# A change to a kernel

A Trainium2 kernel in raw Bass. Each change is traced through the code before it is run; then its result is given, and at the end why.

## The inputs

From the reference program:

~~~python
D_MODEL = 1024
BATCH = 1
SEQ = 256
DEPTH = 1
SC_WIDTH = D_MODEL
CONV_K = 3
GMLP_WIDTH = D_MODEL
GMLP_GROUPS = 8
GMLP_GROUP_DIM = GMLP_WIDTH // GMLP_GROUPS
CHUNK = 128
N_EXPERTS = 32
TOP_K = 4
D_FF = D_MODEL
SWIGLU_LIMIT = 7.0
SWIGLU_ALPHA = 1.702
MOE_BLOCK = 256
NORM_EPS = 1e-6
D_IN = 3 * SC_WIDTH + 2 * GMLP_WIDTH + 2 * D_MODEL
kernel_name = "hybrid_conv_gmlp_moe_adaln_trunk"
_drawn_inputs = setup_inputs
def setup_inputs(seed: int = 0) -> dict:
    key = jax.random.key(seed)
    ks = jax.random.split(key, 19)
    def nrm(k, shape, std):
        return jax.random.normal(k, shape, jnp.float32) * std
    return {
        "x": nrm(ks[0], (BATCH, SEQ, D_MODEL), 1.0),
        "c": nrm(ks[1], (BATCH, D_MODEL), 1.0),
        "w_ada": nrm(ks[2], (DEPTH, D_MODEL, 6 * D_MODEL), 0.5 * D_MODEL ** -0.5),
        "b_ada": nrm(ks[3], (DEPTH, 6 * D_MODEL), 0.1),
        "norm_mix_g": 1.0 + nrm(ks[4], (DEPTH, D_MODEL), 0.05),
        "w_in": nrm(ks[5], (DEPTH, D_MODEL, D_IN), D_MODEL ** -0.5),
        "conv_w": nrm(ks[6], (DEPTH, CONV_K, SC_WIDTH), CONV_K ** -0.5),
        "w_spatial": nrm(ks[7], (DEPTH, GMLP_GROUPS, CHUNK, CHUNK), CHUNK ** -0.5),
        "b_spatial": 1.0 + nrm(ks[8], (DEPTH, GMLP_GROUPS, CHUNK), 0.1),
        "ln_v_g": 1.0 + nrm(ks[9], (DEPTH, GMLP_WIDTH), 0.05),
        "w_out": nrm(ks[10], (DEPTH, D_MODEL, D_MODEL), D_MODEL ** -0.5),
        "norm_ffn_g": 1.0 + nrm(ks[11], (DEPTH, D_MODEL), 0.05),
        "router_w": nrm(ks[12], (DEPTH, D_MODEL, N_EXPERTS), D_MODEL ** -0.5),
        "router_b": nrm(ks[13], (DEPTH, N_EXPERTS), 0.01),
        "w_gate_up": nrm(ks[14], (DEPTH, N_EXPERTS, D_MODEL, 2 * D_FF), D_MODEL ** -0.5),
        "b_gate_up": nrm(ks[15], (DEPTH, N_EXPERTS, 2 * D_FF), 0.02),
        "w_down": nrm(ks[16], (DEPTH, N_EXPERTS, D_FF, D_MODEL), D_FF ** -0.5),
        "b_down": nrm(ks[17], (DEPTH, N_EXPERTS, D_MODEL), 0.02),
        "final_norm_g": 1.0 + nrm(ks[18], (D_MODEL,), 0.05),
    }
def setup_inputs(seed=0):
    import zlib
    import numpy as np
    out = dict(_drawn_inputs(seed))
    spreads = {}
    factors = {'b_spatial': 3.601, 'ln_v_g': 6.097, 'router_b': 11.754, 'b_gate_up': 8.0, 'b_down': 8.0}
    for name, (base, spread) in spreads.items():
        noise = np.random.default_rng([zlib.crc32(name.encode()), seed]).standard_normal(out[name].shape)
        drawn = base * np.exp(spread * noise) if base else spread * noise
        out[name] = __import__('jax').numpy.asarray(drawn.astype(out[name].dtype))
    for name, factor in factors.items():
        out[name] = (out[name] * factor).astype(out[name].dtype)
    return out
~~~

## The kernel

This version passes the check below. Parts that the changes do not touch are left out, as marked.

~~~python
import concourse.bass as bass
from concourse import mybir
from contextlib import ExitStack
def hybrid_trunk(nc, x_in, c_in, w_ada, b_ada, norm_mix_g, w_in, conv_w, w_spatial, b_spatial, ln_v_g,
                 w_out, norm_ffn_g, router_w, router_b, w_gate_up, b_gate_up, w_down, b_down,
                 final_norm_g, out):
    f32r = mybir.dt.float32r
    f32, i32, u32, bf16 = mybir.dt.float32, mybir.dt.int32, mybir.dt.uint32, mybir.dt.bfloat16
    ALU, ACT, AX = mybir.AluOpType, mybir.ActivationFunctionType, mybir.AxisListType
    ds = bass.ds
    P = 128
    DEPTH, D, D_IN = w_in.shape
    T = x_in.shape[1]
    E = router_w.shape[2]
    FF = w_down.shape[2]
    NG = w_spatial.shape[1]
    TOP_K = 4
    LIMIT, ALPHA, EPS = 7.0, 1.702, 1e-6
    TA = T // P
    KT = D // P
    HALF = 512
    NH = D // HALF
    CAP = 32
    MAXR = T // CAP
    NQ = P // CAP
    QC = D // NQ
    KQ = QC // P
    ALL_ROUNDS = T * TOP_K // CAP + E
    QW = HALF // P
    assert DEPTH == 1 and T == 2 * P and D == 2 * HALF and FF == D and NG == KT and E == 32
    SC_X, SC_B, SC_C, U_, V_, GATE_A, GATE_B = range(7)
# ... lines 32 to 39 left out
    PARTS = 2
# ... lines 41 to 66 left out
    with ctx:
        def sb(name, shape, dt=f32):
            return ctx.enter_context(nc.sbuf_tensor(name, shape, dt))
        def sem(name):
            return ctx.enter_context(nc.semaphore(name))
# ... lines 72 to 88 left out
        hT = trio[:, 0, :].rearrange("p (k t) -> p k t", t=T)
        x_sb = trio[:, 2, :].rearrange("p (a n) -> p a n", a=TA)
        HV = sb("HV", [P, TA, D])
        mod = sb("mod", [P, 3, HALF])
        EW = sb("EW", [P, 3 * HALF])
        b_gu = sb("b_gu", [P, HALF])
        ident = sb("ident", [P, P])
        iota = sb("iota", [P, CAP])
        pos = sb("pos", [P, TA, E])
        wts = sb("wts", [P, TA, E])
        cols = sb("cols", [P, 8 * KT])
        stat = sb("stat", [P, 56])
# ... lines 101 to 111 left out
        rw = late[:, 3 * P:3 * P + KT * E].rearrange("p (k e) -> p k e", k=KT)
        cond = late[:, 5 * P:5 * P + KT * 32].rearrange("p (k r) -> p k r", k=KT)
        stack = late[:, 7 * P:7 * P + E]
        rb = late[:, 7 * P + E:7 * P + 2 * E]
        cT = late[:, 7 * P + 2 * E:7 * P + 2 * E + KT]
        shm = late[:, 7 * P + 2 * E + KT:7 * P + 2 * E + 2 * KT]
# ... lines 118 to 120 left out
        junk = [tmp[:, D:2 * D], tmp[:, 2 * D:3 * D]]
        hf = tmp[:, D:3 * D].rearrange("p (k t) -> p k t", t=T)
        rows = EW[0:8 * KT, HALF:HALF + P]
        row_sum = stat[:, 2:3]
# ... lines 125 to 146 stand in the diff
        key, key_turned, ahead, rank_row, hit_id, hit_more = [order_row(i) for i in range(6)]
        id_row, more_row, unit_row, upto, passed, hit_round, round_row = [order_row(6 + i) for i in range(7)]
        rank_col, id_col, more_col, owner, expert_col = [stat[:, 51 + i:52 + i] for i in range(5)]
        rounds = mod[0:1, 1, 0:6 * E + 1].bitcast(i32)
        pcol = stat[:, 50:51]
# ... lines 152 to 157 stand in the diff
        SET_AT = [RING + set_of(len(piece_of) - 4 + i) for i in range(3)]
        PLACE = (R1, R2, R0, "spare", 8, 9, R3, SET_AT[1], SET_AT[2], SET_AT[0], 7, "trio")
        TURN = 2
        TURNS = (E - 2) // TURN
# ... lines 162 to 170 left out
        def gate_up_row(u, k):
# ... lines 172 to 174 left out
        def down_row(u, k):
# ... lines 176 to 181 left out
        S = work[:, 0:256].rearrange("p (a s) -> p a s", a=TA)
        Sw = work[:, 256:512].rearrange("p (a s) -> p a s", a=TA)
        gfq = work[:, 640:640 + QC]
        sel = work[:, 896:896 + P].rearrange("p (j s) -> p j s", j=4)
        hg = work[:, 1024:1024 + QC]
        hTg = work[:, 1280:1280 + QC].rearrange("p (q s) -> p q s", q=KQ)
        actT = work[:, 1536:1536 + QC].rearrange("p (q s) -> p q s", q=KQ)
        wts4 = work[:, 1536:1536 + TA * P].rearrange("p (a n) -> p a n", a=TA)
        SwT = work[:, 1792:1792 + T]
        yw = EW[:, HALF + QC:HALF + 2 * QC]
        gs, sg, ua = EW[:, 0:QC], EW[:, HALF:HALF + QC], EW[:, 2 * HALF:2 * HALF + QC]
        gfin = unit_pair(UNITS * (E - 2) + 2)[:, 0, 0:D]
        B = [ctx.enter_context(nc.psum_tensor(f"B{n}", [P, HALF], f32)) for n in range(8)]
# ... lines 195 to 201 stand in the diff
        s_slot = [sem(f"s_slot{n}") for n in range(RING + 2)]
# ... lines 203 to 219 left out
        hh_ready = sem("hh_ready"); hl_ready = sem("hl_ready")
# ... lines 221 to 231 stand in the diff
        gathered = sem("gathered"); hg_ready = sem("hg_ready"); hTg_done = sem("hTg_done")
        hTg_ready = sem("hTg_ready"); gu_done = sem("gu_done"); gmin_ready = sem("gmin_ready")
# ... lines 234 to 236 left out
        down_done = sem("down_done"); released = sem("released")
# ... lines 238 to 246 left out
        VS, NMU, VSS, VVAR, VSTD, VRST = 10, 14, 16, 18, 20, 22
        SS2, VAR2, STD2, RST2 = 24, 30, 32, 34
        SS3, VAR3, STD3, RST3 = 36, 42, 44, 46
        WARM = 49
        EPS_AT = 48
# ... lines 252 to 302 left out
        def _(sp):
            sp.dma_start(x_sb[:, :, :], x_in[0].rearrange("(a p) n -> p a n", p=P)).then_inc(s_x, 16)
            for n, (kind, s, h) in enumerate(units):
# ... lines 306 to 312 left out
                if kind == "ada" and s == 0:
                    side, kind_of = h // 2, h % 2
                    c0 = D * kind_of + HALF * side
                    src = w_ada[0].rearrange("(k p) n -> p k n", p=P)[:, :, c0:c0 + HALF]
                    dst = raw_slot(n).rearrange("p (k n) -> p k n", k=KT)
                elif kind == "ada":
                    src = ada_v[h, :, :, 4 * HALF * s:4 * HALF * (s + 1)]
                    dst = raw_slot(n).rearrange("p (k n) -> p k n", k=2)
                elif kind == "in" and s == V_:
                    src = in_v[:, 4 * h:4 * h + 4, V_ * D:V_ * D + D]
                    dst = raw_slot(n).rearrange("p (k n) -> p k n", k=4)
                else:
                    c0 = (s * D if kind == "in" else 0) + h * HALF
                    src = (in_v if kind == "in" else out_v)[:, :, c0:c0 + HALF]
                    dst = raw_slot(n).rearrange("p (k n) -> p k n", k=KT)
# ... lines 328 to 341 left out
                if n == unit_no[TABLES_FFN]:
# ... lines 343 to 345 left out
                    sp.dma_start(rw, router_w[0].rearrange("(k p) e -> p k e", p=P)).then_inc(s_rw, 16)
                    sp.dma_start(rb, router_b[0].partition_broadcast(P)).then_inc(s_rw, 16)
                    for g in range(NQ):
                        sp.dma_start(b_gu[E * g:E * g + E, :], bgu_v[g]).then_inc(s_bgu, 16)
# ... lines 350 to 356 stand in the diff
                    sp.dma_start(unit_pair(u).rearrange("p g n -> p (g n)"), gu_v[e, j]).then_inc(s_unit[u % SLOTS], 16)
                elif PLACE[u % SLOTS] == "trio":
                    sp.dma_start(unit_pair(u), dn_v[e, j - NQ]).then_inc(s_unit[u % SLOTS], 16)
                else:
                    sp.dma_start(unit_pair(u).rearrange("p g n -> p (g n)"),
                                 dn_v[e, j - NQ].rearrange("p g n -> p (g n)")).then_inc(s_unit[u % SLOTS], 16)
# ... lines 363 to 378 left out
            load(7, 1)
            sp.wait_ge(mix_part, 2)
            load(8, 1)
# ... lines 382 to 388 stand in the diff
            def expert_in(q):
                return sp.value_load(expert_at[0:1, ds(q, 1)], min_val=0, max_val=E - 1)
            def next_expert(q, u0, last=False):
                before = freed_before(q)
                e = expert_in(q + TURN)
                for j in range(UNITS - 1 if last else UNITS):
# ... lines 395 to 405 stand in the diff
            for g, s_half in enumerate((s_unit[u % SLOTS], s_last)):
                sp.dma_start(unit_pair(u)[:, g, :], dn_v[e, 1, :, g, :]).then_inc(s_half, 16)
            before = freed_before(E - 2)
            sp.wait_ge(released, before + 3)
# ... lines 410 to 416 left out
        def _(pool):
# ... lines 418 to 440 left out
            one(G_.memset(stack, 0.0), None)
            for j in range(4):
# ... lines 443 to 449 stand in the diff
                        allow_small_or_imprecise_dtypes=True), None)
            for q in range(FIXED):
# ... lines 452 to 462 stand in the diff
            pool.nop().then_inc(swT_ready, 1)
        @block.scalar
        def _(act):
            A = nc.scalar.activation
# ... lines 467 to 469 left out
            act.dma_start(rows[5 * KT:7 * KT, :], b_ada[0][0:2 * D].rearrange("(k p) -> k p", p=P)).then_inc(s_rows, 16)
# ... lines 471 to 486 left out
            def tokens_high(k):
                act.wait_ge(xnT_done, 1)
                act.wait_ge(scale_ready, k // 4 + 1)
                A(hh[:, k, :], B[k // 2][:, T * (k % 2):T * (k % 2) + T], ACT.Identity,
                  scale=scm[:, k:k + 1], bias=shm[:, k:k + 1]).then_inc(hh_ready, 1)
# ... lines 492 to 518 left out
            for h in range(NH):
                for n, s in enumerate(SECTIONS):
                    for b in range(2):
# ... lines 522 to 539 left out
                        else:
# ... lines 541 to 546 left out
                            A(sig, bank, ACT.Sigmoid).then_inc(sec_act, 1)
# ... lines 548 to 550 left out
            for h in range(NH):
# ... lines 552 to 580 stand in the diff
                A(sg, gs, ACT.Sigmoid, scale=ALPHA).then_inc(sig_ready, 1)
                act.wait_ge(gathered, n + 2)
                A(halves(hg), paired(Db[:, 0:QC]), ACT.Copy).then_inc(hg_ready, 1)
                act.wait_ge(actT_done, n + 1)
                A(actT, Xb[:, 0:QC].rearrange("p (q s) -> p q s", q=KQ), ACT.Copy).then_inc(actT_ready, 1)
                act.wait_ge(swT_done, n + 1)
                A(SwT, Ub[:, 0:T], ACT.Copy).then_inc(swT_ready, 1)
            act.wait_ge(table_ready, 2)
# ... lines 589 to 593 left out
            def square(n):
# ... lines 595 to 597 left out
                A(squares[n], Yb[n // NH][n % NH][:, :], ACT.Square,
                  accum_out=stat[:, SS3 + n:SS3 + n + 1]).then_inc(x3_sq, 1)
            def deviation(a):
                act.wait_ge(x3_var, a + 1)
                A(stat[:, STD3 + a:STD3 + a + 1], stat[:, VAR3 + a:VAR3 + a + 1], ACT.Sqrt, scale=1.0 / D,
                  bias=stat[:, EPS_AT:EPS_AT + 1]).then_inc(x3_std, 1)
# ... lines 604 to 615 left out
        def _(dve):
            V = nc.vector
            steps = [0]
            def step(ins):
                steps[0] += 1
                ins.then_inc(dve_step, 1)
                dve.wait_ge(dve_step, steps[0])
# ... lines 623 to 773 left out
            dve.wait_ge(fhT_done, 1)
            st_ = B[6][:, :].rearrange("p (q j r) -> p j q r", q=QW, j=4)
            V.tensor_copy(shm.rearrange("p (j q) -> p j q", j=NH), st_[:, 2:4, :, 0]).then_inc(fhT_ready, 1)
            dve.wait_ge(s_gffn, 16 * NH)
            dve.wait_ge(mod_ready, 2)
            V.scalar_tensor_tensor(mod[0:64, 2, :], mod[0:64, 2, :], 1.0, gffn, ALU.add, ALU.mult).then_inc(fs_row, 1)
            dve.wait_ge(fs_row, 1)
            for g in range(NQ):
# ... lines 782 to 789 stand in the diff
                dve.wait_ge(mix_done, n + 1)
                dve.wait_ge(gm_sb, 4 * (h + 1))
                step(V.tensor_tensor(HV[:, a, cs], B[n][:, :], gate[h], ALU.mult))
                V.tensor_tensor(x_sb[:, a, cs], x_sb[:, a, cs], HV[:, a, cs], ALU.add).then_inc(x2_ready, 1)
                dve.wait_ge(x2_ready, n + 1)
# ... lines 795 to 839 stand in the diff
            def select(e):
                for a in range(TA):
                    V.tensor_scalar(S[:, a, :].rearrange("p (g s) -> p g s", g=NQ), iota[:, :].unsqueeze(1).broadcast_to([P, NQ, CAP]),
                                    pos[:, a, ds(e, 1)], None, ALU.is_equal).then_inc(s_ready, 1)
            def select_weighted(e):
                for a in range(TA):
                    V.tensor_scalar(Sw[:, a, :].rearrange("p (g s) -> p g s", g=NQ), iota[:, :].unsqueeze(1).broadcast_to([P, NQ, CAP]),
                                    pos[:, a, ds(e, 1)], wts[:, a, ds(e, 1)], ALU.is_equal, ALU.mult).then_inc(sw_ready, 1)
            def select_bias(e):
                V.tensor_copy(sel, ident[:, :].rearrange("p (g e) -> p g e", g=NQ)[:, :, ds(e, 1)].broadcast_to([P, NQ, CAP])).then_inc(sel_ready, 1)
# ... lines 850 to 869 stand in the diff
            step(V.tensor_scalar(ahead, key, key_turned[:, 0:1], 0.0, ALU.is_gt, ALU.add, accum_out=rank_col))
            step(V.transpose(key_turned, rank_at))
            step(V.transpose(rank_row, rank_col.broadcast_to([P, E])))
            step(V.scalar_tensor_tensor(hit_more, rank_row, key_turned[:, 0:1], nover, ALU.is_equal, ALU.mult, accum_out=more_col))
# ... lines 874 to 876 left out
            V.tensor_copy(expert_at, id_row[0:1, :]).then_inc(order_ready, 1)
# ... lines 878 to 890 left out
            def one_round(n):
                e = dve.value_load(expert_of[0:1, ds(n + 1, 1)], min_val=0, max_val=E - 1)
                dve.wait_ge(gathered, n + 1)
                dve.wait_ge(pos_moved, n + 1)
                select(e)
                dve.wait_ge(gu_done, n + 1)
                V.tensor_scalar(halves(gs), paired(GU[:, 0:QC]), LIMIT, None, ALU.min).then_inc(gmin_ready, 1)
                V.tensor_scalar(halves(ua), paired(GU[:, QC:2 * QC]), LIMIT, -LIMIT, ALU.min, ALU.max).then_inc(clip_done, 1)
                dve.wait_ge(sig_ready, n + 1)
                V.tensor_tensor(gs, gs, sg, ALU.mult).then_inc(gs_ready, 1)
                dve.wait_ge(gs_ready, n + 1)
                dve.wait_ge(clip_done, n + 1)
                V.scalar_tensor_tensor(ua, ua, 1.0, gs, ALU.add, ALU.mult).then_inc(act_ready, 1)
                dve.wait_ge(hTg_done, n + 2)
                V.tensor_copy(hTg, G[:, 0:QC].rearrange("p (q s) -> p q s", q=KQ)).then_inc(hTg_ready, 1)
                dve.wait_ge(swT_done, n + 1)
                select_weighted(e)
                select_bias(e)
                dve.wait_ge(sw_ready, TA * n + 2 * TA)
                V.tensor_scalar(pos[:, :, ds(e, 1)], pos[:, :, ds(e, 1)], -float(CAP), None, ALU.add).then_inc(pos_moved, 1)
                dve.wait_ge(down_done, n + 1)
                V.tensor_tensor(yw, Db[:, 0:QC], gfq, ALU.mult).then_inc(yw_ready, 1)
# ... lines 913 to 936 left out
            output(1, 0)
# ... lines 938 to 944 stand in the diff
            def piece_ready(q):
# ... lines 946 to 950 left out
            def keep_warm(n, bank):
                for _ in range(n):
                    TR(bank[:, 0:P], ident[:, :], ident[:, :])
# ... lines 954 to 1087 left out
            def spread(dst, i, j, signal):
                rows_ = slice(32 * j, 32 * j + 32)
                M(dst[:, :], ident[rows_, 32 * j:32 * j + 1].broadcast_to([32, P]), mod[rows_, i, :], start=True, stop=True).then_inc(signal, 1)
            def turn_x(h, a):
                for q in range(QW):
# ... lines 1093 to 1108 stand in the diff
                    for a in range(TA):
                        for k in ks:
# ... lines 1111 to 1116 left out
                        elif a == TA - 1 and ks[0] == 0:
                            t.then_inc(mix_part, 1)
                        if h == NH - 1 and a == 0 and ks[0] == 0:
                            pe.wait_ge(fs_row, 1)
# ... lines 1121 to 1169 stand in the diff
                        t = M(Db[CAP * g:CAP * g + CAP, 0:QC], S[:, a, CAP * g:CAP * g + CAP], HV[:, a, g * QC:(g + 1) * QC],
                              start=(a == 0), stop=(a == TA - 1))
                t.then_inc(gathered, 1)
            def turn(dst, src, signal):
                for q in range(KQ):
                    t = TR(dst[:, P * q:P * q + P], src[:, P * q:P * q + P], ident[:, :])
                t.then_inc(signal, 1)
            def open_sum(a, h):
# ... lines 1178 to 1204 stand in the diff
                    if k % per == 0:
                        pe.wait_ge(s_unit[u % SLOTS], 16 * (USES * turns + unit_uses(u)))
                    if split and k == KT - KQ:
                        pe.wait_ge(s_last, 16)
                    for g in range(NQ):
                        w = rows_of(u, k % per)
                        o = dst[CAP * g:CAP * g + CAP, :]
                        if rows_of is gate_up_row:
                            w = strip(w, g)
                            o = o.rearrange("p (s c q) -> p s c q", s=2, q=KQ)
# ... lines 1215 to 1233 stand in the diff
                            rows_ = slice(CAP * g, CAP * g + CAP)
                            M(Yb[a][h][:, (g % 2) * QC:(g % 2) * QC + QC], SwT[rows_, a * P:(a + 1) * P], yw[rows_, :],
                              start=False, stop=True, skip_group_check=True).then_inc(y_all if last and q == 1 else spread_out, 1)
# ... lines 1237 to 1256 stand in the diff
                turn(G, hg, hTg_done)
                pe.wait_ge(sw_ready, TA * n + TA)
                pe.wait_ge(swT_ready, n + 1)
                for a in range(TA):
# ... lines 1261 to 1285 stand in the diff
def kernel(**inputs):
# ... lines 1287 to 1301 left out
~~~

## The check

Each version is built for the chip and then run in the instruction-level simulator with its race detector on. The run must end, and the outputs must be finite and agree with the reference within bounds. A version can fail by a data race, a semaphore race, a deadlock, NaN or inf, wrong values, a read of memory that it has not written, or a refusal by the build. The simulator fills memory that was never written with NaN and refuses most reads of bytes that still belong to an earlier tile. The race detector takes semaphore waits and drains, with what follows from them, as order. Queue order serves between TensorE's matmuls and transposes, except in the row-tile case below; on another engine it does not order a compute instruction's write after an earlier compute instruction's read, whatever the distance. It also counts as data races, when nothing orders them, two engines on one PSUM bank and 32-partition quadrant, reads included; two matmuls from different row tiles of one tiling mode into one bank and quadrant; and two Pool instructions in which different Q7 cores both read or both write the same 16 partitions, the cores being counted from each operand's start partition. A wait on an engine's compute instruction covers its earlier compute instructions. Most reads of SBUF or PSUM bytes last written under another tensor's name are refused, padding included.

## Change 1, to the kernel above

~~~diff
--- before.py
+++ after.py
@@ -125,22 +125,24 @@
         gffn = EW[0:64, 2 * HALF:3 * HALF]
         gffn_all = EW[:, 2 * HALF:3 * HALF]
         gate = [sig, stmp]
-        b_dn = EW[:, 0:HALF]
-        part = EW[:, 2 * HALF:2 * HALF + T]
+        b_raw, b_dn = EW[:, 0:HALF], mod[:, 2, :]
+        part = EW[:, 2 * HALF:2 * HALF + T + P]
+        sq_junk = EW[:, HALF:2 * HALF]
         wT = EW[:, 2 * HALF + T:2 * HALF + 2 * T]
-        onehot = mod[:, 0, 0:8 * E].rearrange("p (n e) -> p n e", e=E)
-        logits = mod[:, 0, 8 * E:10 * E].rearrange("p (a e) -> p a e", a=TA)
-        mask = mod[:, 0, 10 * E:11 * E].bitcast(bf16).rearrange("p (a e) -> p a e", a=TA)
+        LW = E + 4
+        ABSENT, TAKEN = -3.0e38, -2.0e38
+        zap = mod[:, 0, 0:2 * LW].rearrange("p (a e) -> p a e", a=TA)
+        expd = mod[:, 0, 3 * E:5 * E].rearrange("p (a e) -> p a e", a=TA)
+        logits = mod[:, 0, 8 * E:8 * E + 2 * LW].rearrange("p (a e) -> p a e", a=TA)
+        mask = mod[:, 0, 11 * E:12 * E].bitcast(bf16).rearrange("p (a e) -> p a e", a=TA)
         top = mod[:, 0, 12 * E:12 * E + 16].rearrange("p (a j) -> p a j", a=TA)
-        topi = mod[:, 0, 12 * E + 16:12 * E + 32].bitcast(u32).rearrange("p (a j) -> p a j", a=TA)
-        topf = mod[:, 0, 12 * E + 32:12 * E + 48].rearrange("p (a j) -> p a j", a=TA)
-        topw = mod[:, 0, 12 * E + 48:12 * E + 56].rearrange("p (a j) -> p a j", a=TA)
-        negm = mod[:, 0, 12 * E + 56:12 * E + 58]
-        esum = mod[:, 0, 12 * E + 58:12 * E + 60]
-        shl = mod[:, 0, 12 * E + 64:13 * E + 64]
+        negm = mod[:, 0, 12 * E + 16:12 * E + 18]
+        esum = mod[:, 0, 12 * E + 18:12 * E + 20]
+        shl = mod[:, 0, 13 * E:14 * E]
+        chosen = mod[:, 0, 14 * E:16 * E].rearrange("p (a e) -> p a e", a=TA)
         over = mod[:, 0, 0:E * (MAXR - 1)].rearrange("p (e m) -> p e m", e=E)
         nover = mod[:, 0, E * (MAXR - 1):E * MAXR]
-        FIXED = 2
+        FIXED = 3
         def order_row(i):
             return mod[:, 0, E * i:E * i + E] if i < 7 else mod[:, 0, E * (i + 1):E * (i + 2)]
         handicap, rank_at = mod[:, 1, 7 * E:8 * E], mod[:, 1, 8 * E:9 * E]
@@ -152,6 +154,7 @@
         n_rounds = rounds[:, 0:E]
         freed = rounds[:, E:2 * E]
         total = rounds[:, 2 * E:2 * E + 1]
+        freed_first = rounds[:, 2 * E + 1:2 * E + 2]
         expert_of = rounds[:, 3 * E:3 * E + ALL_ROUNDS + 1]
         expert_at = rounds[:, 5 * E + 1:6 * E + 1]
         UNITS = 6
@@ -195,7 +198,9 @@
         Yb = [B[0:NH], B[NH:2 * NH]]
         GU, Ub, Db, Xb = B[4], B[5], B[6], B[7]
         G = GU[:, 0:QC]
-        ranks = B[4][:, 0:3 * E]
+        ranks = B[7][:, T:T + 3 * E]
+        lg = B[6][:, T + P:T + P + 2 * E].rearrange("p (a e) -> p a e", a=TA)
+        lg_shift = B[6][:, T + P + 2 * E:T + P + 3 * E]
         s_x = sem("s_x"); s_rows = sem("s_rows"); s_bada_rest = sem("s_bada_rest"); s_first = [sem(f"s_first{c}") for c in range(PARTS)]; s_ada_top = sem("s_ada_top"); s_gffn = sem("s_gffn")
         s_ws = sem("s_ws"); s_bs = sem("s_bs"); s_lng = s_rw = sem("s_rw")
         s_bgu = sem("s_bgu"); s_bdn = sem("s_bdn"); s_gfin = sem("s_gfin"); s_out = sem("s_out")
@@ -221,11 +226,11 @@
         mix_done = sem("mix_done"); gm_sb = sem("gm_sb")
         x2_ready = sem("x2_ready"); xs_ready = sem("xs_ready"); x2_sq = sem("x2_sq"); x2_var = sem("x2_var"); x2_std = sem("x2_std")
         fs_row = sem("fs_row"); fs_done = sem("fs_done"); fh_done = sem("fh_done")
-        fhT_done = sem("fhT_done"); fhT_ready = sem("fhT_ready"); shl_done = sem("shl_done"); shl_ready = sem("shl_ready"); h2_ready = sem("h2_ready"); h2T_done = sem("h2T_done"); h2T_act = sem("h2T_act"); h2T_dve = sem("h2T_dve")
+        fhT_done = sem("fhT_done"); fhT_ready = sem("fhT_ready"); h2_ready = sem("h2_ready"); h2T_done = sem("h2T_done"); h2T_act = sem("h2T_act")
         part_done = sem("part_done"); part_ready = sem("part_ready"); lg_done = sem("lg_done")
         top_ready = sem("top_ready"); exp_done = sem("exp_done"); mask_ready = sem("mask_ready")
         wts_ready = sem("wts_ready"); rank_done = sem("rank_done"); wT_done = sem("wT_done")
-        wT_ready = sem("wT_ready"); table_ready = sem("table_ready"); order_ready = sem("order_ready"); list_ready = sem("list_ready"); c_order = sem("c_order"); x_added = sem("x_added"); y_zero = sem("y_zero"); pos_moved = sem("pos_moved"); over_ready = sem("over_ready")
+        wT_ready = sem("wT_ready"); table_ready = sem("table_ready"); order_ready = sem("order_ready"); list_ready = sem("list_ready"); c_order = sem("c_order"); negm_ready = sem("negm_ready"); w4_ready = sem("w4_ready"); first_ready = sem("first_ready"); absent_set = sem("absent_set"); y_zero = sem("y_zero"); pos_moved = sem("pos_moved"); over_ready = sem("over_ready")
         yw_ready = sem("yw_ready"); spread_out = sem("spread_out"); c_eps = sem("c_eps"); gf_used = sem("gf_used")
         s_unit = [sem(f"s_unit{n}") for n in range(SLOTS)]; s_last = sem("s_last")
         s_ready = sem("s_ready"); sw_ready = sem("sw_ready"); sel_ready = sem("sel_ready")
@@ -350,7 +355,7 @@
                     sp.wait_ge(cols_ready, 1)
                     for i in range(TA * NH):
                         h_dn = i % NH
-                        sp.dma_start(b_dn[E * i:E * i + E, :], b_down[0][:, h_dn * HALF:(h_dn + 1) * HALF]).then_inc(s_bdn, 16)
+                        sp.dma_start(b_raw[E * i:E * i + E, :], b_down[0][:, h_dn * HALF:(h_dn + 1) * HALF]).then_inc(s_bdn, 16)
             def load(u, e):
                 j = u % UNITS
                 if j < NQ:
@@ -382,7 +387,7 @@
             sp.wait_ge(mix_done, TA * NH)
             load(9, 1)
             load(10, 1)
-            sp.wait_ge(x_added, 1)
+            sp.wait_ge(spread_out, NQ)
             load(11, 1)
             def freed_before(q):
                 return sp.value_load(freed[0:1, ds(q, 1)], min_val=0, max_val=UNITS * ALL_ROUNDS)
@@ -395,11 +400,15 @@
                     sp.wait_ge(released, before + (j + 1))
                     load(u0 + j, e)
                 return before, e
+            sp.wait_ge(first_ready, 1)
+            before = sp.value_load(freed_first, min_val=0, max_val=UNITS * ALL_ROUNDS)
+            for j in range(UNITS):
+                sp.wait_ge(released, before + (j + 1))
+                load(j, FIXED - 1)
             sp.wait_ge(order_ready, 2)
             with sp.Fori(0, TURNS - 1) as i:
-                for r in range(TURN):
-                    next_expert(TURN * i + r, UNITS * r)
-            next_expert(E - 2 - TURN, 0)
+                for q in range(1, TURN + 1):
+                    next_expert(TURN * i + q, UNITS * (q % TURN))
             before, e = next_expert(E - 1 - TURN, UNITS, last=True)
             u = UNITS * E - 1
             sp.wait_ge(released, before + UNITS)
@@ -443,7 +452,8 @@
                 v = stack[32 * j:32 * j + 32, :]
                 one(G_.affine_select(out=v, in_=v, compare_op=ALU.not_equal, fill=1.0,
                                      base=0, pattern=[[-1, E]], channel_multiplier=1), c_late if j == 3 else None)
-            pool.wait_ge(lg_done, 1)
+            pool.wait_ge(lg_done, TA)
+            pool.wait_ge(x2_sq, TA * NH)
             one(G_.memset(yw, 0.0), y_zero)
             one(G_.memset(SwT, 0.0), y_zero)
             one(G_.iota(handicap, pattern=[[-1, E]], base=0, channel_multiplier=0,
@@ -452,11 +462,12 @@
                 one(G_.memset(handicap[:, q:q + 1], float(E * E * (FIXED - q))), None)
             one(G_.iota(rank_at[:, 0:FIXED], pattern=[[1, FIXED]], base=0, channel_multiplier=0,
                         allow_small_or_imprecise_dtypes=True), None)
-            thirds = rank_at[:, FIXED:E].rearrange("p (g t) -> p t g", t=3)
             few = (E - FIXED) // 3
+            thirds = rank_at[:, FIXED:FIXED + 3 * few].rearrange("p (g t) -> p t g", t=3)
+            over_thirds = rank_at[:, FIXED + 3 * few:E]
             MILD = 2
             for to, n, step, base in ((thirds[:, 0, 0:MILD], MILD, 1, FIXED + few - MILD), (thirds[:, 0, MILD:few], few - MILD, 1, FIXED),
-                                      (thirds[:, 1, :], few, -1, E - 1), (thirds[:, 2, :], few, 1, FIXED + few)):
+                                      (thirds[:, 1, :], few, -1, E - 1), (over_thirds, E - FIXED - 3 * few, 1, FIXED + 2 * few), (thirds[:, 2, :], few, 1, FIXED + few)):
                 one(G_.iota(to, pattern=[[step, n]], base=base, channel_multiplier=0,
                             allow_small_or_imprecise_dtypes=True), c_order if base == FIXED + few else None)
             pool.nop().then_inc(yw_ready, 1)
@@ -552,29 +563,40 @@
                 for q in range(4):
                     A(gate[h][32 * q:32 * q + 32, :], mod[32 * h:32 * h + 32, 1, :], ACT.Copy).then_inc(gm_sb, 1)
             A(stat[:, WARM:WARM + 1], stat[:, VVAR:VVAR + 1], ACT.Sqrt).then_inc(act_step, 1)
+            def turned(h, a):
+                act.wait_ge(h2T_done, TA * h + a + 1)
+                A(hT[:, QW * h:QW * h + QW, a * P:(a + 1) * P], B[TA * h + a][:, :].rearrange("p (k t) -> p k t", t=P), ACT.Copy).then_inc(h2T_act, 1)
             for n in range(TA * NH):
                 act.wait_ge(x2_ready, n + 1)
                 a, h = n % TA, n // TA
-                A(gffn_all, x_sb[:, a, h * HALF:(h + 1) * HALF], ACT.Square,
+                A(sq_junk, x_sb[:, a, h * HALF:(h + 1) * HALF], ACT.Square,
                   accum_out=stat[:, SS2 + 2 * a + h:SS2 + 2 * a + h + 1]).then_inc(x2_sq, 1)
                 act.wait_ge(x2_sq, n + 1)
                 if n == TA - 1:
                     for a2 in range(TA):
-                        act.wait_ge(h2T_done, a2 + 1)
-                        A(hT[:, 0:QW, a2 * P:(a2 + 1) * P], B[a2][:, :].rearrange("p (k t) -> p k t", t=P), ACT.Copy).then_inc(h2T_act, 1)
+                        turned(0, a2)
+                if n == TA:
+                    turned(1, 0)
+            act.wait_ge(part_done, 1)
+            A(part, B[6][:, 0:T + P], ACT.Copy).then_inc(part_ready, 1)
             act.wait_ge(x2_var, 1)
-            A(stat[:, STD2:STD2 + TA], stat[:, VAR2:VAR2 + TA], ACT.Sqrt).then_inc(x2_std, 1)
-            act.wait_ge(h2T_done, 4)
-            A(hT[:, QW:KT, P:T], B[3][:, :].rearrange("p (k t) -> p k t", t=P), ACT.Copy).then_inc(h2T_act, 1)
-            act.wait_ge(part_done, 1)
-            A(part, B[6][:, 0:T], ACT.Copy).then_inc(part_ready, 1)
-            act.wait_ge(top_ready, 1)
+            act.wait_ge(c_eps, 1)
+            A(stat[:, STD2:STD2 + TA], stat[:, VAR2:VAR2 + TA], ACT.Sqrt, scale=1.0 / D,
+              bias=stat[:, EPS_AT:EPS_AT + 1]).then_inc(x2_std, 1)
+            turned(1, 1)
             for a in range(TA):
-                A(topw[:, a, :], top[:, a, 0:TOP_K], ACT.Exp, bias=negm[:, a:a + 1],
-                  accum_out=esum[:, a:a + 1]).then_inc(exp_done, 1)
+                act.wait_ge(top_ready, a + 1)
+                A(negm[:, a:a + 1], top[:, a, 0:1], ACT.Copy, scale=-1.0).then_inc(negm_ready, 1)
+                act.wait_ge(negm_ready, a + 1)
+                A(expd[:, a, :], logits[:, a, 0:E], ACT.Exp, bias=negm[:, a:a + 1]).then_inc(exp_done, 1)
+            act.wait_ge(wts_ready, 1)
+            for a in range(TA):
+                A(wts4[:, a, :].rearrange("p (r e) -> p r e", e=E), chosen[:, a, :].unsqueeze(1).broadcast_to([P, P // E, E]),
+                  ACT.Copy, scale=esum[:, a:a + 1]).then_inc(w4_ready, 1)
             act.wait_ge(gathered, 1)
             A(halves(hg), paired(Db[:, 0:QC]), ACT.Copy).then_inc(hg_ready, 1)
             act.wait_ge(wT_done, 1)
+            act.wait_ge(table_ready, 1)
             A(wT, B[7][:, 0:T], ACT.Copy).then_inc(wT_ready, 1)
             def one_round(n):
                 act.wait_ge(gmin_ready, n + 1)
@@ -782,8 +804,11 @@
                 V.tensor_copy(gfq[CAP * g:CAP * g + CAP, :], mod[64 + 32 * (g // 2):96 + 32 * (g // 2), 2, (g % 2) * QC:(g % 2) * QC + QC]).then_inc(gf_used, 1)
             dve.wait_ge(s_bdn, 16 * TA * NH)
             step(V.tensor_copy(gffn_all[0:2 * E, :], mod[2 * E:4 * E, 2, :]))
-            step(V.tensor_tensor(b_dn[0:2 * E, :], b_dn[0:2 * E, :], gffn_all[0:2 * E, :], ALU.mult))
-            V.tensor_tensor(b_dn[2 * E:4 * E, :], b_dn[2 * E:4 * E, :], mod[2 * E:4 * E, 2, :], ALU.mult).then_inc(gf_used, 1)
+            dve.wait_ge(gf_used, NQ)
+            step(V.tensor_tensor(b_dn[2 * E:4 * E, :], b_raw[2 * E:4 * E, :], mod[2 * E:4 * E, 2, :], ALU.mult))
+            dve.wait_ge(fs_done, NH)
+            V.tensor_tensor(b_dn[0:2 * E, :], b_raw[0:2 * E, :], gffn_all[0:2 * E, :], ALU.mult).then_inc(gf_used, 1)
+            V.memset(logits[:, :, E:LW], ABSENT).then_inc(absent_set, 1)
             for n in range(TA * NH):
                 a, h = n % TA, n // TA
                 cs = slice(h * HALF, (h + 1) * HALF)
@@ -795,45 +820,34 @@
                 dve.wait_ge(fs_done, h + 1)
                 V.tensor_tensor(HV[:, a, cs], x_sb[:, a, cs], B[6 + h][:, :], ALU.mult).then_inc(xs_ready, 1)
             dve.wait_ge(x2_sq, TA * NH)
-            step(V.tensor_tensor(stat[:, VAR2:VAR2 + TA], stat[:, SS2:SS2 + 4:2], stat[:, SS2 + 1:SS2 + 4:2], ALU.add))
-            V.tensor_scalar(stat[:, VAR2:VAR2 + TA], stat[:, VAR2:VAR2 + TA], 1.0 / D, EPS, ALU.mult, ALU.add).then_inc(x2_var, 1)
-            dve.wait_ge(h2T_done, 3)
-            V.tensor_copy(hT[:, QW:KT, 0:P], B[2][:, :].rearrange("p (k t) -> p k t", t=P)).then_inc(h2T_dve, 1)
+            V.tensor_tensor(stat[:, VAR2:VAR2 + TA], stat[:, SS2:SS2 + 4:2], stat[:, SS2 + 1:SS2 + 4:2], ALU.add).then_inc(x2_var, 1)
             dve.wait_ge(x2_std, 1)
             step(V.reciprocal(stat[:, RST2:RST2 + TA], stat[:, STD2:STD2 + TA]))
             def h_norm(h, a):
                 cs = slice(h * HALF, (h + 1) * HALF)
                 dve.wait_ge(fh_done, h + 1)
                 V.scalar_tensor_tensor(HV[:, a, cs], HV[:, a, cs], stat[:, RST2 + a:RST2 + a + 1], B[4 + h][:, :], ALU.mult, ALU.add).then_inc(h2_ready, 1)
+            def choose(a):
+                dve.wait_ge(lg_done, a + 1)
+                if a == 0:
+                    step(V.tensor_tensor(shl, lg_shift, rb, ALU.add))
+                step(V.scalar_tensor_tensor(logits[:, a, 0:E], lg[:, a, :], stat[:, RST2 + a:RST2 + a + 1], shl, ALU.mult, ALU.add))
+                V.max(top[:, a, :], logits[:, a, 0:E]).then_inc(top_ready, 1)
+                dve.wait_ge(top_ready, a + 1)
+                step(V.memset(top[:, a, TOP_K:8], ABSENT))
+                step(V.match_replace(zap[:, a, :], top[:, a, :], logits[:, a, :], TAKEN))
+                V.tensor_tensor(mask[:, a, :], zap[:, a, 0:E], logits[:, a, 0:E], ALU.not_equal).then_inc(mask_ready, 1)
+            def keep_chosen(a):
+                dve.wait_ge(exp_done, a + 1)
+                dve.wait_ge(mask_ready, a + 1)
+                step(V.scalar_tensor_tensor(chosen[:, a, :], expd[:, a, :], 1.0, mask[:, a, :], ALU.mult, ALU.mult, accum_out=esum[:, a:a + 1]))
             h_norm(0, 0)
+            dve.wait_ge(absent_set, 1)
+            choose(0)
+            choose(1)
             h_norm(0, 1)
             h_norm(1, 0)
-            dve.wait_ge(shl_done, 1)
-            V.tensor_tensor(shl, B[0][:, 0:E], rb, ALU.add).then_inc(shl_ready, 1)
-            dve.wait_ge(shl_ready, 1)
-            dve.wait_ge(lg_done, 1)
-            for a in range(TA):
-                step(V.scalar_tensor_tensor(logits[:, a, :], B[6][:, T + a * E:T + (a + 1) * E], stat[:, RST2 + a:RST2 + a + 1],
-                                            shl, ALU.mult, ALU.add))
-            for a in range(TA):
-                step(V.max(top[:, a, :], logits[:, a, :]))
-            V.tensor_scalar(negm, top[:, :, 0], -1.0, None, ALU.mult).then_inc(top_ready, 1)
-            for a in range(TA):
-                step(V.max_index(topi[:, a, :], top[:, a, :], logits[:, a, :]))
-            step(V.tensor_copy(topf, topi))
-            oh = onehot.rearrange("p (a j) e -> p a j e", a=TA)
-            for a in range(TA):
-                step(V.tensor_tensor(oh[:, a], iota[:, 0:E].unsqueeze(1).broadcast_to([P, TOP_K, E]),
-                                     topf[:, a, 0:TOP_K].unsqueeze(2).broadcast_to([P, TOP_K, E]), ALU.is_equal))
-            for a in range(TA):
-                V.tensor_reduce(mask[:, a, :], oh[:, a].rearrange("p j e -> p e j"), AX.X, ALU.max).then_inc(mask_ready, 1)
-            h_norm(1, 1)
-            dve.wait_ge(exp_done, TA)
             dve.wait_ge(mask_ready, TA)
-            step(V.reciprocal(esum, esum))
-            step(V.tensor_tensor(topw, topw, esum.unsqueeze(2).broadcast_to([P, TA, TOP_K]), ALU.mult))
-            for a in range(TA):
-                step(V.tensor_tensor(oh[:, a], oh[:, a], topw[:, a, :].unsqueeze(2).broadcast_to([P, TOP_K, E]), ALU.mult))
             dve.wait_ge(rank_done, 1)
             step(V.scalar_tensor_tensor(pos[:, :, :], ranks[:, 0:TA * E].rearrange("p (a e) -> p a e", a=TA), 1.0, mask, ALU.add, ALU.mult))
             step(V.tensor_scalar(pos[:, :, :], pos[:, :, :], -1.0, None, ALU.add))
@@ -850,20 +864,24 @@
             dve.wait_ge(c_iota, 1)
             dve.wait_ge(c_ident, 1)
             select(0)
+            h_norm(1, 1)
             for a in range(TA):
-                V.tensor_reduce(wts[:, a, :], oh[:, a].rearrange("p j e -> p e j"), AX.X, ALU.add).then_inc(wts_ready, 1)
-            dve.wait_ge(wts_ready, TA)
-            V.tensor_copy(wts4.rearrange("p a (r e) -> p a r e", e=E), wts[:, :, :].unsqueeze(2).broadcast_to([P, TA, P // E, E])).then_inc(wts_ready, 1)
+                keep_chosen(a)
+            V.reciprocal(esum, esum).then_inc(wts_ready, 1)
+            dve.wait_ge(wts_ready, 1)
             step(V.scalar_tensor_tensor(over, ranks[:, TA * E:TA * E + E].unsqueeze(2).broadcast_to([P, E, MAXR - 1]), 1.0 / CAP,
                                         iota[:, 1:MAXR].unsqueeze(1).broadcast_to([P, E, MAXR - 1]), ALU.mult, ALU.is_gt))
             step(V.tensor_reduce(nover, over, AX.X, ALU.add))
             V.tensor_scalar(n_rounds[:, 0:FIXED], nover[0:1, 0:FIXED], 1.0, None, ALU.add).then_inc(table_ready, 1)
+            V.tensor_scalar(freed_first, nover[0:1, 0:1], float(UNITS), None, ALU.mult).then_inc(first_ready, 1)
+            dve.wait_ge(hTg_done, 1)
+            V.tensor_copy(hTg, G[:, 0:QC].rearrange("p (q s) -> p q s", q=KQ)).then_inc(hTg_ready, 1)
+            select_bias(0)
+            V.tensor_tensor(wts[:, :, :], chosen, esum.unsqueeze(2).broadcast_to([P, TA, E]), ALU.mult).then_inc(wts_ready, 1)
+            dve.wait_ge(wts_ready, 2)
             select_weighted(0)
-            select_bias(0)
             dve.wait_ge(sw_ready, TA)
             V.tensor_scalar(pos[:, :, 0:1], pos[:, :, 0:1], -float(CAP), None, ALU.add).then_inc(pos_moved, 1)
-            dve.wait_ge(hTg_done, 1)
-            V.tensor_copy(hTg, G[:, 0:QC].rearrange("p (q s) -> p q s", q=KQ)).then_inc(hTg_ready, 1)
             dve.wait_ge(c_order, 1)
             step(V.scalar_tensor_tensor(key, nover, float(E), handicap, ALU.mult, ALU.add))
             step(V.transpose(key_turned, key))
@@ -938,7 +956,7 @@
         @block.tensor
         def _(pe):
             M = nc.tensor.matmul
-            WARM_FIRST, WARM_SPLIT, WARM_RANK = 40, 8, 16
+            WARM_FIRST, WARM_SPLIT = 40, 8
             TR = nc.tensor.transpose
             def arrived(n):
                 pe.wait_ge(*landed(n))
@@ -1093,16 +1111,25 @@
                     k = QW * h + q
                     t = TR(B[TA * h + a][:, P * q:P * q + P], HV[:, a, k * P:(k + 1) * P], ident[:, :])
                 t.then_inc(h2T_done, 1)
-            def route(ks):
+            def route_early():
+                for k in range(4):
+                    M(B[6][32 * k:32 * k + 32, 0:T], rw[:, k, :], hT[:, k, :], start=True, stop=True)
+                for k in range(KT):
+                    j = k % 4
+                    t = M(B[6][32 * j:32 * j + 32, T:T + P], rw[:, k, :], shm[:, k:k + 1].broadcast_to([P, P]), start=(k < 4), stop=(k >= 4))
+                t.then_inc(part_done, 1)
+            def route(a, ks, first=False):
                 for k in ks:
-                    j = k % 4
-                    t = M(B[6][32 * j:32 * j + 32, 0:T], rw[:, k, :], hT[:, k, :], start=(k < 4), stop=(k >= 4))
+                    t = M(lg[:, a, :], hT[:, k, a * P:(a + 1) * P], rw[:, k, :], start=(first and k == ks[0]), stop=(not first and k == KT - 1))
                 return t
+            def residual(a, h):
+                M(Yb[a][h][:, :], ident[:, :], x_sb[:, a, h * HALF:(h + 1) * HALF],
+                  start=True, stop=True, skip_group_check=True).then_inc(spread_out, 1)
             pe.wait_ge(c_late, 1)
             pe.wait_ge(mod_ready, 1)
             pe.wait_ge(sec_act, act_bank(NH - 1, GATE_A, 1))
             for h in range(NH):
-                for ks in (range(0, 4), range(4, 6), range(6, 8)):
+                for ks in ((range(0, 4), range(4, 6), range(6, 8)) if h == 0 else (range(0, 4), range(4, 8))):
                     q = V_ALL + HALVES + 2 * h + ks[0] // 4
                     piece_ready(q)
                     rows_h, rows_l = [in_set(w, q).rearrange("p (k n) -> p k n", n=HALF) for w in (wh, wl)]
@@ -1121,49 +1148,45 @@
                             pe.wait_ge(fhT_ready, 1)
                             for i in range(NH):
                                 spread(B[6 + i], 2, i, fs_done)
+                        if h == NH - 1 and a == 0 and ks[0] == 4:
+                            pe.wait_ge(xs_ready, TA)
+                            for a2 in range(TA):
+                                turn_x(0, a2)
                     if h == 0 and ks[0] == 0:
                         pe.wait_ge(sec_act, act_bank(NH - 1, GATE_B, 1))
                         pe.wait_ge(sp_used, NG // 2)
                         for q in range(QW):
                             t = TR(B[6][:, P * q:P * q + P], mod[:, 1, P * q:P * q + P], ident[:, :])
                         t.then_inc(fhT_done, 1)
-                    if h == NH - 1 and ks[0] == 4:
-                        pe.wait_ge(xs_ready, TA)
-                        for a in range(TA):
-                            turn_x(0, a)
                 if h == 0:
                     for i in range(NH):
                         spread(B[4 + i], 1, 2 + i, fh_done)
-            pe.wait_ge(h2T_act, 2)
+            pe.wait_ge(xs_ready, TA + 1)
+            turn_x(1, 0)
+            pe.wait_ge(h2T_act, TA)
             pe.wait_ge(s_rw, 32)
-            route(range(0, 4))
-            for k in range(KT):
-                t = M(B[0][:, 0:E], shm[:, k:k + 1].broadcast_to([P, P]), rw[:, k, :], start=(k == 0), stop=(k == KT - 1))
-            t.then_inc(shl_done, 1)
-            for a in range(TA):
-                pe.wait_ge(xs_ready, TA + a + 1)
-                turn_x(1, a)
-            pe.wait_ge(h2T_dve, 1)
-            pe.wait_ge(h2T_act, 3)
-            route(range(4, 8)).then_inc(part_done, 1)
-            keep_warm(5, B[1])
+            route_early()
+            pe.wait_ge(h2T_act, TA + 1)
+            route(0, (4, 5), first=True)
+            pe.wait_ge(xs_ready, TA + 2)
+            turn_x(1, 1)
+            route(0, (6, 7))
             pe.wait_ge(part_ready, 1)
-            for a in range(TA):
-                t = M(B[6][:, T + a * E:T + (a + 1) * E], part[:, a * P:(a + 1) * P], stack, start=True, stop=True)
-            t.then_inc(lg_done, 1)
-            pe.wait_ge(shl_ready, 1)
-            for a in range(TA):
-                for h in range(NH):
-                    t = M(Yb[a][h][:, :], ident[:, :], x_sb[:, a, h * HALF:(h + 1) * HALF],
-                          start=True, stop=True, skip_group_check=True)
-            t.then_inc(x_added, 1)
+            M(lg[:, 0, :], part[:, 0:P], stack, start=False, stop=True)
+            M(lg_shift, part[:, T:T + P], stack, start=True, stop=True).then_inc(lg_done, 1)
+            M(lg[:, 1, :], part[:, P:T], stack, start=True, stop=False)
+            pe.wait_ge(h2T_act, TA + 2)
+            route(1, range(4, 8)).then_inc(lg_done, 1)
+            residual(0, 0)
             pe.wait_ge(mask_ready, TA)
-            pe.wait_ge(h2_ready, TA)
             M(ranks[:, 0:E], below, mask[:, 0, :], start=True, stop=True)
             M(ranks[:, E:2 * E], below, mask[:, 1, :], start=True, stop=False)
             M(ranks[:, E:2 * E], ones, mask[:, 0, :], start=False, stop=True)
             M(ranks[:, 2 * E:3 * E], ones, mask[:, 0, :], start=True, stop=False)
             M(ranks[:, 2 * E:3 * E], ones, mask[:, 1, :], start=False, stop=True).then_inc(rank_done, 1)
+            residual(0, 1)
+            residual(1, 0)
+            residual(1, 1)
             def gather():
                 for a in range(TA):
                     for g in range(NQ):
@@ -1178,27 +1201,21 @@
                 rows_ = slice(E * (NH * a + h), E * (NH * a + h) + E)
                 M(Yb[a][h][:, :], wT[rows_, a * P:(a + 1) * P], b_dn[rows_, :],
                   start=False, stop=True, skip_group_check=True).then_inc(spread_out, 1)
-            keep_warm(WARM_RANK, B[7])
             pe.wait_ge(s_ready, TA)
             pe.wait_ge(h2_ready, TA * NH)
             gather()
-            pe.wait_ge(wts_ready, TA + 1)
+            pe.wait_ge(w4_ready, TA)
             for a in range(TA):
                 t = TR(B[7][:, a * P:(a + 1) * P], wts4[:, a, :], ident[:, :])
             t.then_inc(wT_done, 1)
             pe.wait_ge(hg_ready, 1)
+            turn(G, hg, hTg_done)
             pe.wait_ge(table_ready, 1)
-            turn(G, hg, hTg_done)
-            pe.wait_ge(wT_ready, 1)
-            pe.wait_ge(gf_used, NQ + 1)
-            for a in range(TA):
-                for h in range(NH):
-                    open_sum(a, h)
             pe.wait_ge(y_zero, 2)
             pe.wait_ge(s_bgu, 16 * NQ)
             rnd = pe.alloc_register("pe_round")
             pe.reg_mov(rnd, 0)
-            def stream(dst, src, rows_of, u0, turns, first, split=False):
+            def stream(dst, src, rows_of, u0, turns, split=False, after_first=None):
                 per = KQ if rows_of is gate_up_row else 2 * KQ
                 for k in range(KT):
                     u = u0 + k // per
@@ -1215,19 +1232,21 @@
                         else:
                             w = w[:, g * QC:(g + 1) * QC]
                         t = M(o, src[:, k % KQ, CAP * (k // KQ):CAP * (k // KQ) + CAP], w,
-                              start=(first and k == 0), stop=(k == KT - 1))
+                              start=(k == 0), stop=(k == KT - 1))
                     if k % per == per - 1 and k < KT - 1:
                         t.then_inc(released, 1)
+                    if k == per - 1 and after_first is not None:
+                        after_first()
                 return t
             def bias():
                 pairs = b_gu[:, :].rearrange("p (c j q) -> p c j q", j=2, q=KQ)
                 for g in range(NQ):
                     for s in range(2):
                         M(GU[CAP * g:CAP * g + CAP, s * QC:(s + 1) * QC].rearrange("p (c q) -> p c q", q=KQ),
-                          sel[:, NH * s + g // 2, :], pairs[:, :, g % 2, :], start=(s == 0), stop=False)
-            def scatter(n, last=False):
+                          sel[:, NH * s + g // 2, :], pairs[:, :, g % 2, :], start=False, stop=False)
+            def scatter(n, biased, last=False):
                 for q in range(2):
-                    pe.wait_ge(spread_out, 2 * NQ * n + NQ * (q + 1))
+                    pe.wait_ge(spread_out, 2 * NQ * n + NQ * (q + 1 + biased))
                     for a in range(TA):
                         for h in range(NH):
                             g = 2 * h + (q + a) % 2
@@ -1237,20 +1256,21 @@
             def wait_outputs(n):
                 pe.wait_ge(yw_ready, n + 1)
                 pe.wait_ge(swT_ready, n + 1)
-            def one_round(r, turns, split):
+            def one_round(r, turns, biased, split):
                 n = pe.snap(rnd, min_val=0, max_val=ALL_ROUNDS)
                 u0 = UNITS * r
-                pe.wait_ge(sel_ready, n + 1)
                 pe.wait_ge(hTg_ready, n + 1)
-                bias()
-                stream(GU, hTg, gate_up_row, u0, turns, False).then_inc(gu_done, 1)
+                def bias_now():
+                    pe.wait_ge(sel_ready, n + 1)
+                    bias()
+                stream(GU, hTg, gate_up_row, u0, turns, after_first=bias_now).then_inc(gu_done, 1)
                 pe.wait_ge(yw_ready, n + 1)
                 pe.wait_ge(s_ready, TA * n + 2 * TA)
                 gather()
                 pe.wait_ge(gu_done, n + 1)
                 pe.nop().then_inc(released, 1)
                 wait_outputs(n)
-                scatter(n)
+                scatter(n, biased)
                 pe.wait_ge(act_ready, n + 1)
                 turn(Xb, ua, actT_done)
                 pe.wait_ge(hg_ready, n + 2)
@@ -1261,25 +1281,32 @@
                     t = TR(Ub[:, a * P:(a + 1) * P], Sw[:, a, :], ident[:, :])
                 t.then_inc(swT_done, 1)
                 pe.wait_ge(actT_ready, n + 1)
-                stream(Db[:, 0:QC], actT, down_row, u0 + NQ, turns, True, split).then_inc(down_done, 1)
+                stream(Db[:, 0:QC], actT, down_row, u0 + NQ, turns, split).then_inc(down_done, 1)
                 pe.wait_ge(down_done, n + 1)
                 pe.nop().then_inc(released, 1)
                 pe.reg_add(rnd, rnd, 1)
-            def expert(e, r, turns, split=False):
+            def expert(e, r, turns, biased=0, split=False):
                 more = pe.value_load(n_rounds[0:1, ds(e, 1)], min_val=1, max_val=MAXR)
                 with pe.Fori(0, more):
-                    one_round(r, turns, split)
+                    one_round(r, turns, biased, split)
             with nc.Fori(0, TURNS, engines=[pe.engine], hint_back_edge=True) as i:
                 for r in range(TURN):
                     expert(TURN * i + r, r, i)
                 pe.wait_ge(order_ready, 3)
-            expert(E - 2, 0, TURNS)
-            expert(E - 1, 1, TURNS, split=True)
+            pe.wait_ge(wT_ready, 1)
+            pe.wait_ge(gf_used, NQ + 1)
+            n = pe.snap(rnd, min_val=0, max_val=ALL_ROUNDS)
+            pe.wait_ge(spread_out, 2 * NQ * n + NQ)
+            for a in range(TA):
+                for h in range(NH):
+                    open_sum(a, h)
+            expert(E - 2, 0, TURNS, biased=1)
+            expert(E - 1, 1, TURNS, biased=1, split=True)
             n = pe.snap(rnd, min_val=0, max_val=ALL_ROUNDS)
             pe.wait_ge(swT_ready, n + 1)
             pe.wait_ge(hTg_ready, n + 1)
             wait_outputs(n)
-            scatter(n, last=True)
+            scatter(n, 1, last=True)
 _INS = ["x", "c", "w_ada", "b_ada", "norm_mix_g", "w_in", "conv_w", "w_spatial", "b_spatial", "ln_v_g",
         "w_out", "norm_ffn_g", "router_w", "router_b", "w_gate_up", "b_gate_up", "w_down", "b_down",
         "final_norm_g"]
~~~

### Trace

1. The hunks in order.
- Views: `b_raw` in EW, `b_dn = mod[:, 2, :]`, wider `part`, `sq_junk`, new `zap/expd/logits/mask/chosen` in `mod[:, 0]`, `FIXED = 3`.
- `freed_first`, taken from `rounds`.
- `ranks` moves to B[7]; `lg` and `lg_shift` are placed in B[6].
- Semaphores: four removed, four added.
- SP: `b_raw` load, `load(11, 1)` waits on `spread_out`, a fixed third expert, a shifted loop.
- Pool: new waits, `over_thirds`.
- ACT: `turned`, Sqrt with scale, Exp, `wts4`, `wT` waits on `table_ready`.
- DVE: `b_dn` product, `choose`, `keep_chosen`, reordered table work.
- PE: `route_early`, `route`, `residual`, new logits matmuls, bias after the first unit, `open_sum` moved late, `scatter` offsets.

2. Is `freed_first` in bounds? `rounds` has 6·32+1 = 193 columns. `total` is column 64, `freed_first` is 65 and `expert_of` starts at 96. It fits.

3. `mod[:, 0]` columns: `zap` 0:72, `expd` 96:160, `logits` 256:328, `mask` 352:384, `top` 384:400, `negm` 400:402, `esum` 402:404, `shl` 416:448, `chosen` 448:512. They are disjoint. `over` (0:224) covers `expd`, but it is written after `keep_chosen`, which waited on `exp_done` and is a `step`. `order_row(12)` = 13·32:14·32 ends at 448, so `chosen` is spared.

4. SP loop: TURNS = 15, i = 0..13, q = 1..28, so `expert_in` takes 3..30. The tail `next_expert(29)` takes 31. Expert 2 comes from `load(j, FIXED - 1)`. The u0 for q = 1 is 6 (rank 3, odd), which matches `expert(.., r=1)`. The Pool split has few = 9, 27 slots plus `over_thirds` of 2 with values 21, 22; thirds hold 3..11, 12..20 and 31..23. All 29 ranks are covered.

5. B[6] layout: route_early writes 0:256 and 256:384. `lg[:, 0]` is 384:416, `lg[:, 1]` is 416:448 and `lg_shift` is 448:480. All of it is one 2 KiB bank, and `lg` spans 128 partitions, so all four quadrants.

6. Written-bits in B[6]. The Trainium skill, "PSUM — Partial Sum Buffer", states that a start matmul clears the bits of the whole bank on its quadrants and leaves the data. In route_early, the T-column matmuls are complete singles before the shift group starts. The shift group has k<4 start per quadrant and k≥4 accumulate. `route(0, (4, 5), first=True)` starts at k = 4; 5, 6, 7 and `M(lg[:, 0, :], part[:, 0:P], stack, start=False, stop=True)` accumulate. `turn_x(1, 1)` between them goes to B[3]. Next `lg_shift` starts, then `lg[:, 1]` starts and k = 4..7 accumulate. No open group is cut. One oddity: `route(0, (6, 7))` sets stop at k = 7 and a further start=False matmul follows. The same page gives the last flag no effect on the chip; whether the builder objects, the Trainium skill does not say.

7. Is ACT's copy `A(part, B[6][:, 0:T + P], ACT.Copy)` ordered with PE writes into B[6]? It waits `part_done` 1, after route_early. The next PE write into B[6] is `route(0, (4, 5), first=True)`, behind `pe.wait_ge(h2T_act, TA + 1)`, value 3. The ACT order is: turned(0,0) → 1, turned(0,1) → 2 at n = 1, turned(1,0) → 3 at n = 2, then Square n = 3, then the `part` copy. So value 3 is reached before the copy is even issued. `pe.wait_ge(part_ready, 1)` stands only after `route(0, (6, 7))`. `xs_ready` 4 comes from DVE and depends on `mix_done`, `x2_ready` and `fs_done`, not on the copy. On the ACT side, the copy follows `part_done` only, and the `x2_sq` 4 wait does not involve later PE work. The four matmuls into `lg[:, 0]` (columns 384:416) and the ACT read of columns 0:384 are therefore unordered, in one bank, on all quadrants. The columns differ, but the check counts two engines on one bank and quadrant, and the PSUM page says a different address in that bank and quadrant still collides. This is a data race on every schedule.

8. Does DVE's read of `lg[:, 0]` meet PE's writes of `lg[:, 1]`? `choose(0)` waits `lg_done` 1, then reads `lg_shift` and `lg[:, 0, :]` from B[6]. Directly after the incrementing matmul, PE issues `M(lg[:, 1, :], part[:, P:T], stack, start=True, stop=False)` with no wait. `route(1, ..)` waits `h2T_act` 4, from `turned(1, 1)`, which ACT issues before its `top_ready` waits, so nothing ties it to DVE's read. This is a second unordered pair in B[6], later than step 7.

9. An earlier reader of B[6]: DVE reads `B[6 + h]` for `xs_ready`, with h = 0 at n = 0, 1. route_early follows `xs_ready` 3, which closes it.

10. B[7]: DVE reads it at n = 2, 3; `ranks` writes follow `mask_ready` 2, later in DVE's queue. DVE reads `ranks` for `over` after `wts_ready` 1. ACT's `wts4` also follows `wts_ready` 1, and PE's `TR(B[7][:, a * P:..], wts4..)` waits `w4_ready` 2 only. The removed `wts_ready` TA+1 wait never covered `over`, and did not have to, since `ranks` was then in B[4]. Now the `over` read and the transposes share B[7] with no wait between them: a third conflict. The new `table_ready` wait covers only ACT's `wT` read.

11. `spread_out` counts: four residuals give 4, which releases SP's `load(11, 1)`. `scatter(0, 0)` waits 4 at q = 0 and 8 at q = 1, and ends at 12 = 8·1 + 4. After n rounds the count is 8n+4; `open_sum` waits for that and adds 4; the biased waits are 8n+8 and 8n+12. The counts agree.

12. Deadlock? `choose(0)` needs `lg_done` 1, which needs `part_ready`. ACT issues the copy before `x2_var` and `x2_std`, and it needs only `part_done` and `x2_sq`. `lg_done` 2 needs turned(1,1), which needs `x2_var` from DVE, given before `choose`. `fs_done` NH is now awaited before `xs_ready`; PE's spread needs `fs_row` and `fhT_ready`, both earlier on DVE. No cycle shows in the printed lines.

13. Bias with start=False now follows k = 0, 1 of `stream`, whose k = 0 start writes all 512 columns per quadrant, so it accumulates. The `b_dn` product has both SBUF inputs on the same start partition (64 and 64, then 0 and 0). It overwrites `mod[:, 2]` rows 0:64 after `fs_done` NH and rows 64:128 after `gf_used` NQ. The `match_replace` operand rules are not stated in the Trainium skill.

14. Weighing. Step 7 holds on every schedule and is met first; steps 8 and 10 follow. A builder refusal over the stop flag or `match_replace` rests on unknown behaviour and ranks lower. The forecast is a PSUM bank conflict in B[6] between ACT's `part` copy and the `route(0, ..)` matmuls.

Verdict before the run: it fails with a data race (chance of passing: 6 in 100).

### Result

The version failed with a data race.

~~~text
PsumBankConflict: PSUM bank conflict (core 0): Activation READ(B6) and the earlier PE WRITE(B6) both use PSUM bank 6, partitions 0-31, and nothing orders them: the earlier instruction is PE instruction #1523 and engine Activation is only synchronized with PE instructions through #1521.
Prior Instruction I-3079 :  PE Matmult out=[dt.float32@B6_set+384:[[512, 128], [1, 32]]] in=[dt.float32@tmp_set+6688:[[8192, 128], [1, 32]], dt.float32@trio_set+1280:[[6144, 128], [1, 128]]] start_tensor_calc=False stop_tensor_calc=False tile_size=(128, 128) tile_position=(0, 0) 
Current Instruction I-751 : ACT Activation wait:S[part_done]>=1 out=[dt.float32@EW_set+1024:[[1536, 128], [1, 384]]] in=[dt.float32@B6_set:[[512, 128], [1, 384]], 0, 1, 0] func=ActivationFunctionType.Copy  update:S[part_ready]++1
~~~

## Trying a fix

Step 7 found it: Activation I-751 reads B6 columns 0:384 while PE I-3079, #1523, writes 384:416; synchronization reaches only #1521, `part_done`. `part_ready` must precede `route(0, (4, 5), first=True)`. Steps 8 and 10 need separate banks for `lg` and `table_ready` before the transposes.

~~~diff
--- before.py
+++ after.py
@@ -200,5 +200,5 @@
         G = GU[:, 0:QC]
         ranks = B[7][:, T:T + 3 * E]
-        lg = B[6][:, T + P:T + P + 2 * E].rearrange("p (a e) -> p a e", a=TA)
+        lg = [B[6 + a][:, T + P:T + P + E] for a in range(TA)]
         lg_shift = B[6][:, T + P + 2 * E:T + P + 3 * E]
         s_x = sem("s_x"); s_rows = sem("s_rows"); s_bada_rest = sem("s_bada_rest"); s_first = [sem(f"s_first{c}") for c in range(PARTS)]; s_ada_top = sem("s_ada_top"); s_gffn = sem("s_gffn")
@@ -832,5 +832,5 @@
                 if a == 0:
                     step(V.tensor_tensor(shl, lg_shift, rb, ALU.add))
-                step(V.scalar_tensor_tensor(logits[:, a, 0:E], lg[:, a, :], stat[:, RST2 + a:RST2 + a + 1], shl, ALU.mult, ALU.add))
+                step(V.scalar_tensor_tensor(logits[:, a, 0:E], lg[a], stat[:, RST2 + a:RST2 + a + 1], shl, ALU.mult, ALU.add))
                 V.max(top[:, a, :], logits[:, a, 0:E]).then_inc(top_ready, 1)
                 dve.wait_ge(top_ready, a + 1)
@@ -1121,5 +1121,5 @@
             def route(a, ks, first=False):
                 for k in ks:
-                    t = M(lg[:, a, :], hT[:, k, a * P:(a + 1) * P], rw[:, k, :], start=(first and k == ks[0]), stop=(not first and k == KT - 1))
+                    t = M(lg[a], hT[:, k, a * P:(a + 1) * P], rw[:, k, :], start=(first and k == ks[0]), stop=(a == TA - 1 and k == KT - 1))
                 return t
             def residual(a, h):
@@ -1168,12 +1168,12 @@
             route_early()
             pe.wait_ge(h2T_act, TA + 1)
+            pe.wait_ge(part_ready, 1)
             route(0, (4, 5), first=True)
             pe.wait_ge(xs_ready, TA + 2)
             turn_x(1, 1)
             route(0, (6, 7))
-            pe.wait_ge(part_ready, 1)
-            M(lg[:, 0, :], part[:, 0:P], stack, start=False, stop=True)
+            M(lg[0], part[:, 0:P], stack, start=False, stop=True)
             M(lg_shift, part[:, T:T + P], stack, start=True, stop=True).then_inc(lg_done, 1)
-            M(lg[:, 1, :], part[:, P:T], stack, start=True, stop=False)
+            M(lg[1], part[:, P:T], stack, start=True, stop=False)
             pe.wait_ge(h2T_act, TA + 2)
             route(1, range(4, 8)).then_inc(lg_done, 1)
@@ -1206,4 +1206,5 @@
             gather()
             pe.wait_ge(w4_ready, TA)
+            pe.wait_ge(table_ready, 1)
             for a in range(TA):
                 t = TR(B[7][:, a * P:(a + 1) * P], wts4[:, a, :], ident[:, :])
@@ -1211,5 +1212,4 @@
             pe.wait_ge(hg_ready, 1)
             turn(G, hg, hTg_done)
-            pe.wait_ge(table_ready, 1)
             pe.wait_ge(y_zero, 2)
             pe.wait_ge(s_bgu, 16 * NQ)
~~~

The copy needs nothing from PE after `part_done`, and `table_ready` precedes DVE's `hTg_done` wait, so neither moved wait closes a cycle. B[7] columns 384:416 miss `ranks`, and its `xs_ready` reader has finished. The group of `lg[0]` now closes only at its last matmul. Hidden risks remain in `match_replace`, the Copy with a pointer scale and reused columns of `mod`; a pass is somewhat likelier than not. Chance of passing: 66 in 100.

The patched version passed the check.

The run confirms that the patched program passes the check; it was not run on a chip. The moved `part_ready` wait cures the fault but gives up the overlap of the `part` copy with `route(0, (4, 5), first=True)` and `turn_x(1, 1)`. That step 8 needs separate banks for `lg` is too strong: a wait for DVE's reads before the matmul into `lg[:, 1, :]` would also order that pair. No hunk was tested alone, the changed stop flag included.

## Why change 1 failed

The rule is in the check and in the Trainium skill, "PSUM — Partial Sum Buffer": two engines on one bank and quadrant collide even at disjoint columns. Before the change, the logits matmuls into B[6] stood behind `part_ready`.

A chip would be harmed whenever the accesses overlap in time: by that page, status 1004 and mostly wrong reads into `part` (not run).

The trace in hindsight. Step 7 decided it and holds. The failure came in the simulator, so the build had accepted both the start=False matmul after the stop at k = 7 and `match_replace`, the doubts of steps 6, 13 and 14. The patched version no longer has that stop, so its pass says nothing more of it. Steps 8 and 10 were not reached by the failing run; the patched version removes both pairs, one by a second bank and one by an earlier wait. The pass bears out the counts of step 11 and the absence of a deadlock, which step 12 rested on printed waits, with parts of each engine's code left out.

To carry over. When a change places a new matmul output in spare columns of a PSUM bank that another engine uses, list every access to that bank and find what orders each new matmul with each read or write by another engine in the same quadrants, directly or through other waits; disjoint columns in the same quadrant give no protection.
